# A change to a kernel

A Trainium2 kernel in Tile for eight cores. Each change is traced through the code before it is run; then its result is given, and at the end why.

## The inputs

From the reference program:

~~~python
D_MODEL = 1024
BATCH = 1
SEQ = 512
DEPTH = 1
PLE_DIM = 256
N_ATT_HEADS = 8
ATT_HEAD_DIM = 64
ATT_WIDTH = N_ATT_HEADS * ATT_HEAD_DIM
KV_RANK = 128
N_IDX_HEADS = 8
IDX_HEAD_DIM = 64
TOPK_MAX = 256
Q_BLOCK = 128
D_CONV = 512
CONV_GROUPS = 8
CONV_K = 3
D_FF = 2816
FFN_CONV_K = 3
N_BRANCHES = 2
LN_EPS = 1e-5
DEEPNORM_ALPHA = (2.0 * DEPTH) ** 0.25
DEEPNORM_BETA = (8.0 * DEPTH) ** -0.25
IN_SPLITS = (ATT_WIDTH, KV_RANK, N_IDX_HEADS * IDX_HEAD_DIM, IDX_HEAD_DIM, N_IDX_HEADS,
             D_CONV, D_CONV, D_CONV, D_MODEL, D_MODEL)
IN_WIDTH = sum(IN_SPLITS)
kernel_name = "hybrid_dsa_shortconv_convffn_deepnorm_ple"
~~~

The reference program's inputs, by name, type and shape, before any split over the cores:

~~~text
x: bfloat16 [1, 512, 1024]
p: bfloat16 [1, 1, 512, 256]
ln_emb_g: bfloat16 [1024]
ln_emb_b: bfloat16 [1024]
w_in: bfloat16 [1, 1024, 4808]
b_gate: bfloat16 [1, 2, 1024]
kv_norm_g: bfloat16 [1, 128]
w_uk: bfloat16 [1, 8, 128, 64]
w_uv: bfloat16 [1, 8, 128, 64]
k_idx_ln_g: bfloat16 [1, 64]
k_idx_ln_b: bfloat16 [1, 64]
mix_conv_w: bfloat16 [1, 3, 512]
mix_conv_b: bfloat16 [1, 512]
w_br_att: bfloat16 [1, 512, 1024]
w_br_conv: bfloat16 [1, 512, 1024]
w_o: bfloat16 [1, 1024, 1024]
ln1_g: bfloat16 [1, 1024]
ln1_b: bfloat16 [1, 1024]
w_ffn_up: bfloat16 [1, 1024, 5632]
ffn_conv_w: bfloat16 [1, 3, 5632]
ffn_conv_b: bfloat16 [1, 5632]
w_ffn_down: bfloat16 [1, 2816, 1024]
w_ple_gate: bfloat16 [1, 1024, 1024]
b_ple_gate: bfloat16 [1, 1024]
w_ple: bfloat16 [1, 256, 1024]
ln2_g: bfloat16 [1, 1024]
ln2_b: bfloat16 [1, 1024]
~~~

## The kernel

This version passes the check below. Parts that the changes do not touch are left out, as marked.

~~~python
import numpy as np
import ml_dtypes
from concourse import mybir
import concourse.bass as bass
from concourse.libnrt import PhysicalAddress
from concourse.replica_groups import get_dma_mask_from_physical, logical_to_physical_core_id
BF = mybir.dt.bfloat16
F32 = mybir.dt.float32
FH = mybir.dt.float16
ACTF = mybir.ActivationFunctionType
OP = mybir.AluOpType
AX = mybir.AxisListType
D = 1024
ALPHA = 2.0 ** 0.25
EPS = 1e-5
NEG = -1e30
RG = [list(range(8))]
def input_shard_spec():
    tok = ("core_a", "core_b", "hbm")
    return {
        "x": (None, tok, None),
        "p": (None, None, tok, None),
    }
def kernel(tc, ins, outs):
# ... lines 25 to 36 left out
    with tc.sbuf_pool(name="sb", bufs=1) as sb, tc.sbuf_pool(name="wk", bufs=2) as wk, \
            tc.psum_pool(name="ps", bufs=4) as psb, tc.psum_pool(name="pss", bufs=3) as pss, \
            tc.psum_pool(name="pst", bufs=1) as pst:
        def big(name):
            return psb.tile([128, 512], F32, name=name, tag="big")
        def small(name, shape=(128, 512), dt=F32):
            return pss.tile(list(shape), dt, name=name, tag="small")
        def tpt(name, shape, dt=BF):
            return pst.tile(list(shape), dt, name=name, tag="tp")
        def ld(o, i):
            return sp.dma_start(out=o, in_=i)
        H0 = sb.tile([128, 8, 512], FH, name="H0")
        KK = sb.tile([128, 8, 128], FH, name="KK")
        CC = sb.tile([128, 8, 64], FH, name="CC")
        GA = sb.tile([128, 8, 2, 64], BF, name="GA")
        CY = sb.tile([64, 8, 64], BF, name="CY")
        QL = sb.tile([128, 8, 64], FH, name="QL")
        H1 = [sb.tile([128, 8, w], BF, name=f"H1{j}") for j, w in enumerate((128, 128, 256))]
        H1k = lambda k: H1[min(k // 2, 2)][:, :, 64 * (k - 2 * min(k // 2, 2)):64 * (k - 2 * min(k // 2, 2)) + 64]
        EP = ((0, 2), (2, 5), (5, 8))
        E = [sb.tile([128, 8, 64 * (z - a)], BF, name=f"E{j}") for j, (a, z) in enumerate(EP)]
        OG = [sb.tile([64, 8, w], BF, name=f"OG{j}") for j, w in enumerate((256,) * 4)]
        with tc.collective(replica_groups=RG,
                           shared_outs=[t[:] for t in (H0, KK, CC, QL, GA, CY, *H1, *E, *OG)], sems=16) as cc, \
                tc.manual_schedule():
            sems = list(cc.sems)
            def gather(dst, src):
                s = sems.pop(0)
                inc = cc.remote_dma_broadcast_einops(dst[:], src, remote_sem=s, repeat="R p f -> S p R f")
                cc.wait_inc(s, inc, acquire=[dst[:]])
            def a2a(dst, src):
                s = sems.pop(0)
                inc = cc.remote_dma_broadcast_einops(dst, src, remote_sem=s, rearrange="R P S F -> S P R F")
                cc.wait_inc(s, inc, acquire=[dst])
            idf = sb.tile([128, 256], F32, name="idf")
            dve.memset(idf[:], 0.0)
            ib = sb.tile([128, 128], BF, name="ib")
# ... lines 74 to 76 left out
            wz = sb.tile([128, 512], BF, name="wz")
            dve.memset(wz[:], 0.0)
            half = sb.tile([128, 2], F32, name="half")
            dve.memset(half[:, 0:1], -0.5)
            dve.memset(half[:, 1:2], 0.5)
            def power(o, i, n, e):
                pool.tensor_tensor(out=o, in0=i, in1=half[0:n, e:e + 1], op=OP.pow)
            r8 = lambda v: v.rearrange("(k p) -> k p", p=128)
            row = lambda v: v.rearrange("(o d) -> o d", o=1)
            x_sb = sb.tile([64, D], BF, name="x_sb")
            ld(x_sb[:], ins["x"][0])
            PRa = sb.tile([16, 128], BF, name="PRa")
            act.dma_start(out=PRa[0:8, :], in_=r8(ins["ln_emb_g"][:]))
            ld(PRa[8:16, :], r8(ins["ln_emb_b"][:]))
            gbr = sb.tile([2, D], BF, name="gbr", tag="T5")
            wkq = sb.tile([128, 8, 712], BF, name="wkq", tag="WA")
            w_in = ins["w_in"][0].rearrange("(k p) c -> p k c", p=128)
            ld(wkq[:, :, 640:712], w_in[:, :, 1152:1224])
            ld(gbr[0:1, :], row(ins["ln_emb_g"][:]))
            ld(gbr[1:2, :], row(ins["ln_emb_b"][:]))
            PRb = sb.tile([32, 128], BF, name="PRb")
            dve.memset(PRb[:], 0.0)
# ... lines 99 to 101 left out
            for j in range(2):
                ld(wkq[:, 4 * j:4 * j + 4, 128:640], w_in[:, 4 * j:4 * j + 4, 640:1152])
            ld(wkq[:, :, 0:128], w_in[:, :, 512:640])
            mk_sb = sb.tile([128, 256], BF, name="mk_sb")
            ld(mk_sb[:], c_mk[bass.ds(pid, 1)].rearrange("o p s -> (o p) s"))
            warm = sb.tile([128, 1], F32, name="warm")
            dve.memset(warm[:], 0.0)
            act.activation(out=warm[:], in_=warm[:], func=ACTF.Tanh)
            r8x32 = lambda v: v.rearrange("p (r u) -> p r u", r=8)
            par = lambda v, h: v.rearrange("p (r a u) -> p a r u", r=8, a=2)[:, h]
            def keep_warm(n, alloc):
                d = alloc("wm") if n else None
                for _ in range(n):
                    pe.matmul(d[:], wz[:, 0:128], wz[:], start=True, stop=True)
            tpw = lambda name: tpt(name, [128, 512], F32)
            keep_warm(4, big)
            onec = sb.tile([128, 2], BF, name="onec")
            dve.memset(onec[:, 0:1], 1.0 / 1024.0)
            dve.memset(onec[:, 1:2], -1.0 / 1024.0)
            oner = sb.tile([1, 64], BF, name="oner")
            dve.memset(oner[:], 1.0)
            onef = sb.tile([64, 128], F32, name="onef")
            dve.memset(onef[:], 1.0)
            DL = sb.tile([65, 2, 64], FH, name="DL")
            dve.memset(DL[64:65, 0, :], 0.0)
            dve.memset(DL[64:65, 1, :], 1.0)
            INF = 3.0e38
            srt = sb.tile([128, 129], F32, name="srt")
            mn = sb.tile([128, 130], F32, name="mn")
            dve.memset(mn[:, 128:130], NEG * 0.1)
            fone = sb.tile([128, 1], BF, name="fone")
            dve.memset(fone[:], 1.0)
            dve.memset(srt[:, 0:1], INF)
            PQ = sb.tile([64, 128], BF, name="PQ")
            dve.memset(PQ[:], 0.0)
            PF = sb.tile([32, 352], BF, name="PF")
            dve.memset(PF[:], 0.0)
            qh = sb.tile([128, 4, 128], BF, name="qh")
            ql = sb.tile([128, 4, 128], BF, name="ql")
            dve.memset(qh[:], 0.0)
            dve.memset(ql[:], 0.0)
            mark = sb.tile([1, 4], BF, name="mark")
            cu = wk.tile([64, 514], FH, name="cu", tag="gu")
            pool.memset(cu[:, 0:2], 0.0)
            idh = sb.tile([128, 128], FH, name="idh")
            I2 = sb.tile([128, 64], BF, name="I2")
            dup = sb.tile([128, 2, 128], BF, name="dup")
# ... lines 149 to 152 left out
            st = sb.tile([64, 2, 6], F32, name="st")
# ... lines 154 to 160 left out
            PV = sb.tile([128, 16], F32, name="PV")
            act.copy(PV[:], tp[:])
            GBc = sb.tile([128, 8, 2], BF, name="GBc")
            act.copy(GBc[:], PV[:].rearrange("p (a k) -> p k a", a=2))
            xg = sb.tile([128, 8, 64], F32, name="xg", tag="T1")
            xh = sb.tile([128, 8, 64], BF, name="xh", tag="LNb")
            xl = sb.tile([128, 8, 64], BF, name="xl", tag="LNs")
# ... lines 168 to 170 left out
            mv = sb.tile([64, 2], F32, name="mv")
            dve.bn_aggr(out=mv[:], in_=st[:].rearrange("p a b -> p (a b)"))
            S2 = sb.tile([64, 2], F32, name="S2")
            v2 = sb.tile([64, 1], F32, name="v2")
            rs0 = sb.tile([64, 1], F32, name="rs0")
# ... lines 176 to 179 left out
            for j in range(2):
                dve.tensor_tensor(out=xl[:, K4[j]], in0=xg[:, K4[j]], in1=xh[:, K4[j]], op=OP.subtract)
            keep_warm(3, big)
            GB = sb.tile([2, 72], F32, name="GB")
            pgk = big("pgk")
# ... lines 185 to 191 left out
            R2 = sb.tile([2, 64], F32, name="R2")
            R2b = sb.tile([2, 2, 64], BF, name="R2b")
# ... lines 194 to 201 left out
            dgr = sb.tile([64, 64], F32, name="dgr")
            dve.tensor_scalar(out=dgr[:], in0=idf[0:64, 0:64], scalar1=rs0[:], scalar2=None, op0=OP.mult)
            mvv = sb.tile([64, 2], F32, name="mvv")
            st2 = sb.tile([64, 6], F32, name="st2")
            dve.bn_stats(out=st2[:], in_=pk[:, 0:64])
            wc = sb.tile([64, 8], F32, name="wc")
# ... lines 208 to 210 left out
            rs2 = sb.tile([64, 1], F32, name="rs2")
# ... lines 212 to 218 left out
            PVb = sb.tile([128, 32], F32, name="PVb")
            act.copy(PVb[:], tpb[:])
            col = lambda c: PVb[:, c:c + 1]
            rv = sb.tile([64, 1], F32, name="rv")
# ... lines 223 to 228 left out
            h0y = sb.tile([128, 8, 64], F32, name="h0y", tag="T2")
            h0f = sb.tile([128, 8, 64], F32, name="h0f", tag="HF")
            h0T = sb.tile([128, 8, 64], FH, name="h0T")
            yh = sb.tile([128, 8, 64], BF, name="yh")
            yl = sb.tile([128, 8, 64], BF, name="yl", tag="T3")
# ... lines 234 to 236 left out
            kn = sb.tile([64, 2, 64], F32, name="kn")
# ... lines 238 to 240 left out
            def q_mm(q, t, ks):
                for k in ks:
                    pe.matmul(pqs[t // 2][:, t % 2, :], wkq[:, k, 128 + 128 * t:256 + 128 * t], (yh, yl)[q][:, k, :],
                              start=(q + t % 2 + k == 0), stop=(q == 1 and t % 2 == 1 and k == 7))
            def q_evac(j):
                s2 = slice(2 * j, 2 * j + 2)
                for h in range(2):
                    a, z = 64 * h, 64 * h + 64
                    act.copy(qh[a:z, s2, a:z], pqs[j][a:z])
                for h in range(2):
                    a, z = 64 * h, 64 * h + 64
                    dve.tensor_tensor(out=ql[a:z, s2, a:z], in0=pqs[j][a:z], in1=qh[a:z, s2, a:z], op=OP.subtract)
            def yl_part(j):
                dve.tensor_tensor(out=yl[:, K4[j]], in0=h0y[:, K4[j]], in1=yh[:, K4[j]], op=OP.subtract)
# ... lines 255 to 262 left out
            kc = sb.tile([128, 2, 64], FH, name="kc")
            kf = sb.tile([128, 64], F32, name="kf")
# ... lines 265 to 270 left out
            RSb = sb.tile([128, 64], F32, name="RSb")
            act.copy(RSb[:], prb[:, 0:64])
            rsw = sb.tile([128, 1], F32, name="rsw")
            act.activation(out=rsw[:], in_=prb[:, 64:65], func=ACTF.Copy, scale=float(8 ** -0.5 * 64 ** -0.5))
            wsel = sb.tile([128, 4], F32, name="wsel")
            dve.tensor_scalar(out=wsel[0:64, :], in0=wc[:].rearrange("p (a b) -> p a b", b=2)[:, :, 0],
                              scalar1=rsw[0:64], scalar2=None, op0=OP.mult)
            dve.tensor_scalar(out=wsel[64:128, :], in0=prb[64:128, 72:80].rearrange("p (a b) -> p a b", b=2)[:, :, 1],
                              scalar1=rsw[64:128], scalar2=None, op0=OP.mult)
            for j in range(2):
                dve.tensor_tensor(out=h0f[:, K4[j]], in0=h0y[:, K4[j]], in1=RSb[:].unsqueeze(1).to_broadcast([128, 4, 64]), op=OP.mult)
                act.copy(h0T[:, K4[j]], h0f[:, K4[j]])
            gather(H0, h0T[:].rearrange("p k t -> p (k t)"))
            for j in range(2):
                for t in (2 * j, 2 * j + 1):
                    q_mm(0, t, range(4, 8))
                for t in (2 * j, 2 * j + 1):
                    q_mm(1, t, range(8))
                q_evac(j)
            held = [klast]
            def ldh(o, i):
                d = sp.dma_start(out=o, in_=i)
                if held:
                    tc.add_manual_dep(d.ins, held.pop().ins.name,
                                      mybir.DependencyInfo(mybir.DependencyClass.Sync, mybir.DependencyReason.DATA),
                                      reason="exchange first")
            wgt = sb.tile([128, 2, 8, 128], BF, name="wgt")
            wcx = sb.tile([128, 8, 2, 64], BF, name="wcx")
            wqb = sb.tile([128, 8, 2, 64], BF, name="wqb")
            wuk = sb.tile([128, 64], BF, name="wuk")
            wuv = sb.tile([128, 8, 64], BF, name="wuv")
            for j, c in enumerate((0, 1224)):
                ldh(wqb[:, :, j, :], w_in[:, :, bass.ds(pid * 64 + c, 64)])
            for j in range(2):
                ld(wcx[:, :, j, :], w_in[:, :, bass.ds(pid * 64 + (1736 + 512 * j), 64)])
            ld(wuk[:], ins["w_uk"][0][bass.ds(pid, 1)].rearrange("o r d -> (o r) d"))
            ld(PQ[40:42, :], ins["b_gate"][0][:, bass.ds(pid * 128, 128)])
            ld(PQ[42:45, 0:64], ins["mix_conv_w"][0][:, bass.ds(pid * 64, 64)])
            ld(PQ[45:46, 0:64], ins["mix_conv_b"][:, bass.ds(pid * 64, 64)])
            for j in range(2):
                ld(wgt[:, j], w_in[:, :, bass.ds(pid * 128 + (2760 + 1024 * j), 128)])
            for h in range(2):
                ld(PF[4 * h:4 * h + 3, :], ins["ffn_conv_w"][0][:, bass.ds(pid * 352 + 2816 * h, 352)])
                ld(PF[4 * h + 3:4 * h + 4, :], ins["ffn_conv_b"][:, bass.ds(pid * 352 + 2816 * h, 352)])
            ld(wuv[:], ins["w_uv"][0].rearrange("h r d -> r h d"))
            p_sb = sb.tile([64, 256], BF, name="p_sb")
            ld(p_sb[:], ins["p"][0, 0])
            wpl = sb.tile([128, 2, D], BF, name="wpl")
            ld(wpl[:], ins["w_ple"][0].rearrange("(k p) c -> p k c", p=128))
            Df = sb.tile([128, 4, 64], F32, name="Df")
            Dh = sb.tile([128, 4, 64], BF, name="Dh")
            Dl = sb.tile([128, 4, 64], BF, name="Dl")
            pool.tensor_tensor(out=Df[:], in0=I2[:].unsqueeze(1).to_broadcast([128, 4, 64]),
                               in1=wsel[:].unsqueeze(2).to_broadcast([128, 4, 64]), op=OP.mult)
            pool.tensor_copy(Dh[:], Df[:])
            pool.tensor_tensor(out=Dl[:], in0=Df[:], in1=Dh[:], op=OP.subtract)
            pool.tensor_copy(idh[:], idf[:, 0:128])
            for h in range(2):
                for j in range(2):
                    pool.tensor_copy(dup[:, h, 64 * j:64 * j + 64], ib[:, 64 * h:64 * h + 64])
            rh = sb.tile([128, 4, 512], BF, name="rh", tag="T5")
            rw = sb.tile([128, 4, 512], BF, name="rw", tag="T6")
            psc = small("psc", (128, 256))
            def raw(t):
                pr = big("pr")
                pe.matmul(pr[:], qh[:, t, :], kTs[0], start=True, stop=False)
                pe.matmul(pr[:], qh[:, t, :], kTs[1], start=False, stop=False)
                pe.matmul(pr[:], ql[:, t, :], kTs[0], start=False, stop=True)
                act.activation(out=rh[:, t, :], in_=pr[:], func=ACTF.Relu)
                dve.scalar_tensor_tensor(out=rw[:, t, :], in0=pr[:], scalar=0.0, in1=rh[:, t, :], op0=OP.max, op1=OP.subtract)
            def hsum(t, lo):
                for h in range(2):
                    o = r8x32(psc[64 * h:64 * h + 64, :])
                    if lo:
                        pe.matmul(o, Dh[:, t, :], par(rw[:, t, :], h), start=False, stop=(t == 3))
                    else:
                        pe.matmul(o, Dh[:, t, :], par(rh[:, t, :], h), start=False, stop=False)
                        pe.matmul(o, Dl[:, t, :], par(rh[:, t, :], h), start=False, stop=False)
            for t in range(4):
                raw(t)
            for h in range(2):
                pe.matmul(r8x32(psc[64 * h:64 * h + 64, :]), ib[:, 64 * h:64 * h + 64], r8x32(mk_sb[:]), start=True, stop=False)
            for t in range(4):
                hsum(t, 0)
                if t:
                    hsum(t - 1, 1)
            hsum(3, 1)
            pkc = tpt("pkc", [64, 128], F32)
            for k in range(8):
                pe.matmul(pkc[:], h0T[:, k, :], wkq[:, k, 0:128], start=(k == 0), stop=(k == 7))
            sqj = sb.tile([64, 128], BF, name="sqj")
            ms = sb.tile([64, 1], F32, name="ms")
            act.activation(out=sqj[:], in_=pkc[:], func=ACTF.Square, scale=128.0 ** -0.5, accum_out=ms[:])
            mse = sb.tile([64, 1], F32, name="mse")
            pool.tensor_scalar(out=mse[:], in0=ms[:], scalar1=EPS, scalar2=None, op0=OP.add)
            rc = sb.tile([64, 1], F32, name="rc")
            power(rc[:], mse[:], 64, 0)
            cn = sb.tile([64, 128], FH, name="cn")
            act.activation(out=cn[:], in_=pkc[:], func=ACTF.Copy, scale=rc[:])
            sc = sb.tile([128, 256], F32, name="sc")
            nx = [wk.tile([128, 256], F32, name="nxt") for _ in range(2)]
            def largest(r):
                dve.max(out=srt[:, 1 + 8 * r:9 + 8 * r], in_=(nx[(r + 1) % 2] if r else psc)[:])
            def strike(r):
                dve.match_replace(out=nx[r % 2][:], in_to_replace=srt[:, 1 + 8 * r:9 + 8 * r],
                                  in_values=(nx[(r + 1) % 2] if r else psc)[:], imm_value=-INF)
            NR = 11
            for r in range(NR):
                largest(r)
                if r < NR - 1:
                    strike(r)
                if r == 0:
                    act.copy(sc[:], psc[:])
            def after(i):
                held.append(pool.memset(mark[:, i:i + 1], 0.0))
            pcx, pcb = big("pcx"), big("pcb")
            for k in range(8):
                pe.matmul(pcb[:], wqb[:, k].rearrange("p a c -> p (a c)"), H0[:, :, 64 * k:64 * k + 64], start=(k == 0), stop=(k == 7))
            tpc = tpt("tpc", [128, 64], FH)
            pe.transpose(tpc[:], cn[:], idh[0:64, 0:64])
            cc_ = sb.tile([128, 64], FH, name="ccT")
            act.copy(cc_[:].rearrange("p (a u) -> p a u", a=2), tpc[:].rearrange("p (u a) -> p a u", a=2))
            gather(CC, cc_[:])
            wukT = sb.tile([64, 128], BF, name="wukT")
            tp = small("tpuk", (64, 128), BF)
            pe.transpose(tp[:], wuk[:], ib[:])
            act.copy(wukT[:], tp[:])
            qa = wk.tile([64, 512], FH, name="qa", tag="ua0")
            act.copy(qa[:], pcb[0:64, :])
            gsc = sb.tile([128, 1], F32, name="gsc")
            act.activation(out=gsc[:], in_=col(2), func=ACTF.Copy, scale=0.125)
            pql = small("pql")
            for k in range(8):
                pe.matmul(pcx[:], wcx[:, k].rearrange("p a c -> p (a c)"), H0[:, :, 64 * k:64 * k + 64],
                          start=(k == 0), stop=(k == 7))
                if k == 3:
                    pe.matmul(pql[:], wukT[:], qa[:], start=True, stop=True)
            qs = wk.tile([128, 512], FH, name="qs", tag="ua1")
            act.activation(out=qs[:], in_=pql[:], func=ACTF.Copy, scale=gsc[:])
            a2a(QL[:], qs[:].rearrange("p (s t) -> p s t", s=8))
            after(0)
            wbc = sb.tile([64, 8, D], BF, name="wbc", tag="WC")
            wbv = ins["w_br_conv"][0].rearrange("(k p) c -> p k c", p=64)
            for j in range(2):
                ldh(wbc[:, 4 * j:4 * j + 4], wbv[:, 4 * j:4 * j + 4])
            wo = sb.tile([128, 8, D], BF, name="wo")
            wov = ins["w_o"][0].rearrange("(k p) c -> p k c", p=128)
            ld(wo[:, 0:2], wov[:, 0:2])
            cvb = wk.tile([64, 512], F32, name="cvb", tag="sg")
            act.copy(cvb[:], pcb[64:128, :])
            cvc = wk.tile([64, 512], F32, name="cvc", tag="ua0")
            act.copy(cvc[:], pcx[0:64, :])
            cvx = wk.tile([64, 512], F32, name="cvx", tag="ua1")
            act.copy(cvx[:], pcx[64:128, :])
            pool.tensor_tensor(out=cu[:, 2:514], in0=cvc[:], in1=cvx[:], op=OP.mult)
            PW = sb.tile([128, 64], F32, name="PW")
            PC = sb.tile([128, 3, 32], F32, name="PC")
            tp = small("tpPQ", (128, 64), BF)
            pe.transpose(tp[:], PQ[:], ib[0:64, 0:64])
            act.copy(PW[:], tp[:])
            hb = sb.tile([128, 2], F32, name="hb")
            act.activation(out=hb[:], in_=PW[:, 40:42], func=ACTF.Copy, scale=0.5)
            dgc = sb.tile([64, 3, 64], FH, name="dgc")
            for j in range(3):
                act.activation(out=dgc[:, j, :], in_=idf[0:64, 0:64], func=ACTF.Copy, scale=PW[0:64, 42 + j:43 + j])
            gs = sb.tile([128, 8, 2, 64], BF, name="gs")
            def gate(j, ks=range(8), pg=None):
                pg = pg or small("pg")
                for k in ks:
                    pe.matmul(pg[:], wgt[:, j, k, :], H0[:, :, 64 * k:64 * k + 64], start=(k == 0), stop=(k == 7))
                return pg
            def gate_act(j, pg):
                gt = wk.tile([128, 512], BF, name="gt")
                act.activation(out=gt[:], in_=pg[:], func=ACTF.Tanh, scale=0.5, bias=hb[:, j:j + 1])
                pool.tensor_scalar(out=gs[:, :, j, :], in0=gt[:].rearrange("p (s t) -> p s t", s=8),
                                   scalar1=0.5, scalar2=0.5, op0=OP.mult, op1=OP.add)
            gate_act(0, gate(0))
            pg1 = gate(1, range(2))
            pcv = big("pcv")
            for j in range(3):
                pe.matmul(pcv[0:64, :], dgc[:, j, :], cu[:, j:j + 512], start=(j == 0), stop=(j == 2))
            ca = wk.tile([64, 512], F32, name="ca", tag="ua0")
            act.activation(out=ca[:], in_=pcv[0:64, :], func=ACTF.Identity, bias=PW[0:64, 45:46])
            cy = sb.tile([64, 512], BF, name="cy")
            pool.tensor_tensor(out=cy[:], in0=ca[:], in1=cvb[:], op=OP.mult)
            a2a(CY[:], cy[:].rearrange("p (s t) -> p s t", s=8))
            after(1)
            wba = sb.tile([128, 4, D], BF, name="wba", tag="WD")
            wav = ins["w_br_att"][0].rearrange("(k p) c -> p k c", p=128)
            for j in range(2):
                ldh(wba[:, 2 * j:2 * j + 2], wav[:, 2 * j:2 * j + 2])
            gate(1, range(2, 6), pg1)
            thr = sb.tile([128, 1], F32, name="thr")
            mb = sb.tile([128, 256], BF, name="mb")
            def threshold(lo, hi, sw):
                n = hi - lo + 1
                for h in range(2):
                    dve.tensor_copy(sw[64 * h:64 * h + 64, 0:n], srt[64 - 64 * h:128 - 64 * h, 128 - lo:(127 - hi if hi < 128 else None):-1])
                dve.tensor_tensor(out=mn[:, 129 - n:129], in0=srt[:, lo:hi + 1], in1=sw[:, 0:n], op=OP.min)
                dve.tensor_reduce(out=thr[:], in_=mn[:, 129 - n:130], axis=AX.X, op=OP.max)
            def mask():
                dve.tensor_scalar(out=mb[:], in0=sc[:], scalar1=thr[:], scalar2=NEG, op0=OP.is_lt, op1=OP.mult)
            threshold(128 - 8 * NR, 8 * NR, nx[(NR - 1) % 2])
            fl = sb.tile([128, 1], BF, name="fl")
            dve.tensor_tensor(out=fl[:], in0=srt[:, 8 * NR:8 * NR + 1], in1=thr[:], op=OP.is_gt)
            pfl = small("pfl", (1, 1))
            pe.matmul(pfl[:], fl[:], fone[:], start=True, stop=True)
            gate(1, range(6, 8), pg1)
            gate_act(1, pg1)
            a2a(GA[:].rearrange("p r j t -> p r (j t)"), gs[:].rearrange("p s j t -> p s (j t)"))
            after(2)
            for j in range(1, 4):
                ldh(wo[:, 2 * j:2 * j + 2], wov[:, 2 * j:2 * j + 2])
            mask()
            fli = sb.tile([1, 1], mybir.dt.int32, name="fli")
            dve.tensor_copy(fli[:], pfl[:])
            more = nc.values_load(fli[0:1, 0:1], engines=[mybir.EngineType.DVE], min_val=0, max_val=128)
            with tc.If(more > 0):
                strike(NR - 1)
                for r in range(NR, 16):
                    largest(r)
                    if r < 15:
                        strike(r)
                threshold(0, 128, nx[1])
                mask()
            cN = sb.tile([128, 4, 128], FH, name="cN")
            tp = small("tpcn", (128, 4, 128), FH)
            for r in range(8):
                pe.transpose(tp[64 * (r % 2):64 * (r % 2) + 64, r // 2, :], CC[:, r, :], idh[:])
            act.copy(cN[:], tp[:])
            pls = []
            for t in range(4):
                pl = big("pl")
                pe.matmul(pl[:], QL[:, 2 * t:2 * t + 2, :].rearrange("p h q -> p (h q)"), cTa, start=True, stop=False)
                pls.append(pl)
            GL = sb.tile([65, D], BF, name="GL")
            ld(GL[0:64, :], ins["ln1_g"][:].to_broadcast([64, D]))
            ld(GL[64:65, :], ins["ln1_b"][:])
            bpg = sb.tile([1, D], BF, name="bpg")
            ld(bpg[:], ins["b_ple_gate"][:])
            wup = sb.tile([128, 2, 8, 352], BF, name="wup", tag="WA")
            wupv = ins["w_ffn_up"][0].rearrange("(k p) c -> p k c", p=128)
            for j in range(2):
                for q in range(2):
                    ld(wup[:, j, 4 * q:4 * q + 4],
                       wupv[:, 4 * q:4 * q + 4, bass.ds(pid * 352 + 2816 * j, 352)])
            wpg = sb.tile([128, 8, D], BF, name="wpg", tag="WC")
            wpgv = ins["w_ple_gate"][0].rearrange("(k p) c -> p k c", p=128)
            ld(wpg[:, :, 0:256], wpgv[:, :, 0:256])
            PT = sb.tile([128, 4, 512], FH, name="PT", tag="T5")
            pos = {}
            olT = sb.tile([128, 8, 64], BF, name="olT")
            pats = {}
            atT = sb.tile([128, 4, 64], BF, name="atT")
            nms, exs, sms, dgs = [], [], [], []
            def att_max(t):
                for h in range(2):
                    pe.matmul(par(pls[t][:], h), dup[:, h, :], r8x32(mb[:]), start=False, stop=(h == 1))
                nm = sb.tile([128, 1], F32, name=f"nm{t}")
                dve.tensor_reduce(out=nm[:], in_=pls[t][:], axis=AX.X, op=OP.max, negate=True)
                ex = sb.tile([128, 512], FH, name=f"ex{t}")
                sm = sb.tile([128, 1], F32, name=f"sm{t}")
                act.activation(out=ex[:], in_=pls[t][:], func=ACTF.Exp, bias=nm[:], accum_out=sm[:])
                exs.append(ex)
                sms.append(sm)
            def att_recip(t, eng):
                ri = sb.tile([128, 1], F32, name=f"ri{t}")
                dve.reciprocal(out=ri[:], in_=sms[t][:])
                dg = sb.tile([128, 128], FH, name=f"dg{t}")
                eng.tensor_scalar(out=dg[:], in0=ib[:], scalar1=ri[:], scalar2=1.0, op0=OP.mult, op1=OP.mult)
                dgs.append(dg)
            def att_pp(t, eng):
                pp = big("pp")
                for c in range(4):
                    pe.matmul(pp[:, 128 * c:128 * c + 128], exs[t][:, 128 * c:128 * c + 128], dgs[t][:], start=True, stop=True)
                if eng is act:
                    act.copy(PT[:, t, :], pp[:])
                else:
                    dve.tensor_copy(PT[:, t, :], pp[:])
            def att_out(t):
                if t % 2 == 0:
                    pos[t // 2] = big("po")
                po = pos[t // 2]
                q = 128 * (t % 2)
                for c in range(4):
                    pe.matmul(po[:, q:q + 128], cN[:, c, :], PT[:, t, 128 * c:128 * c + 128],
                              start=(c == 0), stop=(c == 3))
            def att_val(j):
                o = olT[:, 4 * j:4 * j + 4, :].rearrange("p h q -> p (h q)")
                if j == 0:
                    act.activation(out=o, in_=pos[j][:, 0:256], func=ACTF.Copy, scale=col(2))
                else:
                    dve.tensor_scalar(out=o, in0=pos[j][:, 0:256], scalar1=col(2), scalar2=None, op0=OP.mult)
                pats[j] = small("pat", (128, 2, 64))
            def att_val_mm(j):
                for h in range(4 * j, 4 * j + 4):
                    q0 = 64 * (h % 2)
                    pe.matmul(pats[j][q0:q0 + 64, h // 2 - 2 * j, :], wuv[:, h, :], olT[:, h, :], start=True, stop=True)
            pbcs = [small("pbc", (128, 4, 64)) for _ in range(2)]
            gcs = sb.tile([128, 8, 64], F32, name="gcs", tag="T3")
            gcv = sb.tile([128, 8, 64], F32, name="gcv", tag="T4")
            def pbc_mm(ms):
                for m in ms:
                    for r in range(8):
                        pe.matmul(pbcs[m // 4][:, m % 4, :], wbc[:, r, 128 * m:128 * m + 128], CY[:, r, :], start=(r == 0), stop=(r == 7))
            def gate_conv(j):
                act.copy(gcs[:, K4[j]], pbcs[j][:])
                pool.tensor_tensor(out=gcv[:, K4[j]], in0=gcs[:, K4[j]], in1=GA[:, K4[j], 1, :], op=OP.mult)
            for t in range(4):
                att_max(t)
                if t == 2:
                    att_recip(0, pool)
            att_recip(1, pool)
            pbc_mm(range(6))
            att_recip(2, pool)
            att_pp(0, dve)
            att_recip(3, dve)
            gate_conv(0)
            keep_warm(1, tpw)
            att_pp(1, act)
            keep_warm(1, tpw)
            att_pp(2, dve)
            att_pp(3, act)
            att_out(0)
            att_out(1)
            att_val(0)
            att_out(2)
            att_out(3)
            att_val(1)
            att_val_mm(0)
            act.copy(atT[:, 0:2], pats[0][:])
            pbc_mm(range(6, 8))
            att_val_mm(1)
            dve.tensor_copy(atT[:, 2:4], pats[1][:])
            gate_conv(1)
            pbas = [tpt("pba", [128, 4, 64], F32), big("pba")[:, 0:256].rearrange("p (m t) -> p m t", m=4)]
            def pba_mm(j, ks):
                for m in range(4):
                    for k in ks:
                        pe.matmul(pbas[j][:, m, :], wba[:, k, 512 * j + 128 * m:512 * j + 128 * m + 128], atT[:, k, :],
                                  start=(m + k == 0), stop=(m == 3 and k == 3))
            for ks in (range(2), range(2, 4)):
                for j in range(2):
                    pba_mm(j, ks)
            mg1 = sb.tile([128, 8, 64], F32, name="mg1", tag="T1")
            mgT = sb.tile([128, 8, 64], BF, name="mgT")
            pwos = [small("pwo", (128, 4, 64)) for _ in range(2)]
            def pwo_mm(j, ks):
                for m in range(4):
                    for k in ks:
                        pe.matmul(pwos[j][:, m, :], wo[:, k, 512 * j + 128 * m:512 * j + 128 * m + 128], mgT[:, k, :],
                                  start=(m + k == 0), stop=(m == 3 and k == 7))
            tp = small("tpp", (128, 2, 64), BF)
            for k in range(2):
                pe.transpose(tp[:, k, :], p_sb[:, 128 * k:128 * k + 128], ib[0:64, 0:64])
            pTs = sb.tile([128, 2, 64], BF, name="pTs")
            act.copy(pTs[:], tp[:])
            tp = small("tpPF", (128, 3, 32), BF)
            for i in range(3):
                w = 128 if i < 2 else 96
                pe.transpose(tp[0:w, i, :], PF[:, 128 * i:128 * i + w], ib[0:32, 0:32])
            PCv = lambda a, b: (PC[0:(128 if b <= 2 else 96), a:b])
            for a, b in ((0, 2), (2, 3)):
                w = 128 if b <= 2 else 96
                act.copy(PC[0:w, a:b, 0:4], tp[0:w, a:b, 0:4])
                act.activation(out=PC[0:w, a:b, 4:8], in_=tp[0:w, a:b, 4:8], func=ACTF.Copy, scale=0.5)
            for j in range(2):
                K2 = [slice(4 * j + 2 * q, 4 * j + 2 * q + 2) for q in range(2)]
                for q in range(2):
                    dve.tensor_tensor(out=mg1[:, K2[q]], in0=pbas[j][:, 2 * q:2 * q + 2, :], in1=GA[:, K2[q], 0, :], op=OP.mult)
                for q in range(2):
                    dve.tensor_tensor(out=mgT[:, K2[q]], in0=mg1[:, K2[q]], in1=gcv[:, K2[q]], op=OP.add)
                if j == 0:
                    for q in range(2):
                        for h in range(2):
                            pwo_mm(h, range(2 * q, 2 * q + 2))
                else:
                    for h in range(2):
                        pwo_mm(h, range(4, 8))
            class LN:
                def __init__(self, name, gl):
                    self.n, self.gl = name, gl
                    self.y = sb.tile([128, 8, 64], F32, name=name + "y", tag="T2")
                    self.yb = sb.tile([128, 8, 64], BF, name=name + "yb", tag="LNb")
                    self.ysq = sb.tile([128, 8, 64], BF, name=name + "sq", tag="LNs")
                    self.pm = tpt(name + "pm", [64, 3], F32)
                def stats(self, j):
                    s = K4[j]
                    dve.tensor_copy(self.yb[:, s], self.y[:, s])
                    act.activation(out=self.ysq[:, s], in_=self.y[:, s], func=ACTF.Square)
                def stats_mm(self, warm=3):
                    keep_warm(warm, big)
                    for j in range(2):
                        for q, t in ((0, self.yb), (1, self.ysq)):
                            for k in range(4 * j, 4 * j + 4):
                                pe.matmul(self.pm[:, 2 * q:2 + q], t[:, k, :], onec[:, 0:2 - q], start=(q + k == 0), stop=(q == 1 and k == 7))
                def rstd(self):
                    n, s = self.n, self.pm
                    v = sb.tile([64, 2], F32, name=n + "v")
                    dve.tensor_scalar(out=v[:, 0:1], in0=s[:, 0:1], scalar1=s[:, 1:2], scalar2=s[:, 2:3], op0=OP.mult, op1=OP.add)
                    dve.tensor_scalar(out=v[:, 1:2], in0=v[:, 0:1], scalar1=EPS, scalar2=EPS, op0=OP.add, op1=OP.max)
                    self.rm = sb.tile([64, 1], F32, name=n + "rm")
                    power(self.rm[:], v[:, 1:2], 64, 0)
                def coef(self, fill):
                    n = self.n
                    self.rstd()
                    dve.tensor_scalar(out=DL[0:64, 0, :], in0=ib[0:64, 0:64], scalar1=self.rm[:], scalar2=None, op0=OP.mult)
                    dve.tensor_scalar(out=DL[0:64, 1, :], in0=ib[0:64, 0:64], scalar1=self.rm[:], scalar2=self.pm[:, 1:2],
                                      op0=OP.mult, op1=OP.mult)
                    self.ab = []
                    fill()
                    for j in range(2):
                        ab = big(n + "ab")
                        for k in range(4):
                            c = 512 * j + 128 * k
                            pe.matmul(ab[:, 128 * k:128 * k + 128], self.gl[:, c:c + 128],
                                      DL[:].rearrange("p a t -> p (a t)"), start=True, stop=True)
                        self.ab.append(ab[:].rearrange("p (k a t) -> p k a t", k=4, a=2))
                    self.z = sb.tile([128, 8, 64], F32, name=n + "z", tag="T3")
                def mul(self, j):
                    dve.tensor_tensor(out=self.z[:, K4[j]], in0=self.y[:, K4[j]], in1=self.ab[j][:, :, 0, :], op=OP.mult)
                def add(self, j, o):
                    return dve.tensor_tensor(out=o[:, K4[j]], in0=self.z[:, K4[j]], in1=self.ab[j][:, :, 1, :], op=OP.add)
            plv = sb.tile([128, 8, 64], F32, name="plv")
            def ple_value():
                ppl = small("ppl", (128, 8, 64))
                for m in range(8):
                    for k in range(2):
                        pe.matmul(ppl[:, m, :], wpl[:, k, 128 * m:128 * m + 128], pTs[:, k, :], start=(k == 0), stop=(k == 1))
                act.activation(out=plv[:], in_=ppl[:], func=ACTF.Copy, scale=0.5)
                keep_warm(4, big)
                return plv
            l1 = LN("l1", GL)
            for j in range(2):
                dve.scalar_tensor_tensor(out=l1.y[:, K4[j]], in0=h0f[:, K4[j]], scalar=ALPHA, in1=pwos[j][:], op0=OP.mult, op1=OP.add)
                act.activation(out=l1.ysq[:, K4[j]], in_=l1.y[:, K4[j]], func=ACTF.Square)
            for j in range(2):
                dve.tensor_copy(l1.yb[:, K4[j]], l1.y[:, K4[j]])
            l1.stats_mm()
            l1.coef(ple_value)
            keep_warm(3, tpw)
            h1T = sb.tile([128, 8, 64], BF, name="h1T")
            h1f = sb.tile([128, 8, 64], F32, name="h1f")
            def l1_mul(k, n):
                dve.tensor_tensor(out=l1.z[:, k:k + n], in0=l1.y[:, k:k + n], in1=l1.ab[k // 4][:, k % 4:k % 4 + n, 0, :], op=OP.mult)
            def l1_add(k, n):
                held.append(dve.tensor_tensor(out=h1T[:, k:k + n], in0=l1.z[:, k:k + n], in1=l1.ab[k // 4][:, k % 4:k % 4 + n, 1, :], op=OP.add))
                gather(H1[k // 2], h1T[:, k:k + n].rearrange("p k t -> p (k t)"))
            l1_mul(0, 2)
            l1_mul(2, 2)
            l1_add(0, 2)
            l1_add(2, 2)
            l1_mul(4, 4)
            l1_add(4, 4)
            for j in range(2):
                l1.add(j, h1f)
            wdn = sb.tile([128, 3, D], BF, name="wdn", tag="WB")
            for i in range(3):
                w = 128 if i < 2 else 96
                ldh(wdn[0:w, i], ins["w_ffn_down"][0][bass.ds(pid * 352 + i * 128, w), :])
            for q in range(2):
                ldh(wpg[:, 4 * q:4 * q + 4, 256:1024], wpgv[:, 4 * q:4 * q + 4, 256:1024])
            gb2 = sb.tile([64, 2, D], BF, name="gb2", tag="T5")
            ld(gb2[:, 0], ins["ln2_g"][:].to_broadcast([64, D]))
            ld(gb2[:, 1], ins["ln2_b"][:].to_broadcast([64, D]))
            pgt = sb.tile([128, 8, 64], F32, name="pgt", tag="T4")
            res = sb.tile([128, 8, 64], F32, name="res", tag="HF")
            def ple(m0, n):
                ppg = small("ppg", (128, n, 64))
                c = [128 * (m0 + m) for m in range(n)]
                for m in range(n):
                    pe.matmul(ppg[:, m, :], bpg[:, c[m]:c[m] + 128], oner[:], start=(m == 0), stop=False)
                for m in range(n):
                    for k in range(8):
                        pe.matmul(ppg[:, m, :], wpg[:, k, c[m]:c[m] + 128], h1T[:, k, :], start=False, stop=(m == n - 1 and k == 7))
                ms = slice(m0, m0 + n)
                act.activation(out=pgt[:, ms], in_=ppg[:], func=ACTF.Tanh, scale=0.5)
                dve.scalar_tensor_tensor(out=plv[:, ms], in0=pgt[:, ms], scalar=1.0, in1=plv[:, ms], op0=OP.add, op1=OP.mult)
                dve.scalar_tensor_tensor(out=res[:, ms], in0=h1f[:, ms], scalar=ALPHA, in1=plv[:, ms], op0=OP.mult, op1=OP.add)
            ple(0, 2)
            fT = sb.tile([128, 3, 512], BF, name="fT", tag="T6")
            W3 = (128, 128, 96)
            pus, uas = {}, {}
            def up_mm(i, h, ks):
                w = W3[i]
                if (i, h) not in pus:
                    pus[i, h] = big("pu")
                for k in ks:
                    pe.matmul(pus[i, h][0:w, :], wup[:, h, k, 128 * i:128 * i + w],
                              H1k(k), start=(k == 0), stop=(k == 7))
            def up_evac(i, h):
                w, r, pu = W3[i], 4 * h, pus[i, h]
                ua = wk.tile([128, 512], F32, name=f"ua{h}")
                act.activation(out=ua[0:w, :], in_=pu[0:w, :], func=ACTF.Identity, scale=PC[0:w, i, r + 2:r + 3], bias=PC[0:w, i, r + 3:r + 4])
                uas[i, h] = ua
            def up_tap(i, h, d):
                w, r, pu, ua = W3[i], 4 * h + 2 - d, pus[i, h], uas[i, h]
                dve.scalar_tensor_tensor(out=ua[0:w, d:512], in0=pu[0:w, 0:512 - d], scalar=PC[0:w, i, r:r + 1],
                                         in1=ua[0:w, d:512], op0=OP.mult, op1=OP.add)
            def up_gate(i):
                w = W3[i]
                sg = wk.tile([128, 512], F32, name="sg")
                act.activation(out=sg[0:w, :], in_=uas[i, 0][0:w, :], func=ACTF.Tanh, scale=0.5)
                gu = wk.tile([128, 512], F32, name="gu")
                if i < 2:
                    pool.tensor_tensor(out=gu[0:w, :], in0=uas[i, 0][0:w, :], in1=sg[0:w, :], op=OP.mult)
                    pool.tensor_tensor(out=gu[0:w, :], in0=gu[0:w, :], in1=uas[i, 0][0:w, :], op=OP.add)
                else:
                    dve.scalar_tensor_tensor(out=gu[0:w, :], in0=sg[0:w, :], scalar=1.0, in1=uas[i, 0][0:w, :],
                                             op0=OP.add, op1=OP.mult)
                return gu
            def up_fin(i, gu):
                w = W3[i]
                dve.tensor_tensor(out=fT[0:w, i, :], in0=gu[0:w, :], in1=uas[i, 1][0:w, :], op=OP.mult)
# ... lines 785 to 799 left out
            D2a = sb.tile([128, 4096], BF, name="D2a", tag="WD")
            D2 = [D2a[:, 512 * a:512 * z].rearrange("p (s m t) -> p s m t", s=8, t=64) for a, z in EP]
            pds = {}
            def down_mm(m, iis):
                if m not in pds:
                    pds[m] = (big, big, small, small, small, tpw, big, big)[m]("pd")
                for i in iis:
                    w = W3[i]
                    pe.matmul(pds[m][:], wdn[0:w, i, 128 * m:128 * m + 128], fT[0:w, i, :], start=(i == 0), stop=(i == 2))
            def down_ev(m):
                j = next(j for j, (a, z) in enumerate(EP) if m < z)
                o = D2[j][:, :, m - EP[j][0], :]
                src = pds[m][:].rearrange("p (s t) -> p s t", s=8)
                if m == 7:
                    act.copy(o[:, 0:4], src[:, 0:4])
                    dve.tensor_copy(o[:, 4:8], src[:, 4:8])
                elif m % 2 == 0:
                    act.copy(o, src)
                else:
                    dve.tensor_copy(o, src)
# ... lines 820 to 824 left out
            for j, (a, z) in enumerate(EP):
                for m in range(a, z):
                    down_mm(m, (1, 2) if m == 7 else (2,))
                    down_ev(m)
                a2a(E[j][:], D2[j].rearrange("p s m t -> p s (m t)"))
            l2 = LN("l2", None)
            yT = [big("yT") for _ in range(2)]
            def to_rows(j):
                for k in range(4 * j, 4 * j + 4):
                    pe.transpose(yT[j][0:64, 128 * (k - 4 * j):128 * (k - 4 * j) + 128], l2.y[:, k, :], idf[:, 0:128])
            def merge(j):
                a, z = EP[j]
                pf = small("pf", (128, z - a, 64))
                for r in range(8):
                    pe.matmul(pf[:].rearrange("p m t -> p (m t)"), ib[:], E[j][:, r, :], start=(r == 0), stop=(r == 7))
                dve.tensor_tensor(out=l2.y[:, a:z], in0=res[:, a:z], in1=pf[:], op=OP.add)
                act.activation(out=l2.ysq[:, a:z], in_=l2.y[:, a:z], func=ACTF.Square)
                dve.tensor_copy(l2.yb[:, a:z], l2.y[:, a:z])
# ... lines 843 to 851 left out
            orow = sb.tile([64, D], BF, name="orow", tag="T4")
            ov = out[0].rearrange("(r q) c -> q r c", q=64)
            QC = [(256 * q, 256 * q + 256) for q in range(4)]
            ot = [sb.tile([64, 512], F32, name="ot", tag=("T1", "T3")[j]) for j in range(2)]
            def centre(a, z):
                j = a // 512
                dve.scalar_tensor_tensor(out=ot[j][:, a - 512 * j:z - 512 * j], in0=yT[j][0:64, a - 512 * j:z - 512 * j],
                                         scalar=l2.pm[:, 1:2], in1=gb2[:, 0, a:z], op0=OP.add, op1=OP.mult)
# ... lines 860 to 866 left out
            so = [sems.pop(0) for _ in QC]
            for arm in tc.SwitchCoreId([mybir.EngineType.Pool, mybir.EngineType.SP], n=128):
                me = arm.logical % 8
                phys = [logical_to_physical_core_id(arm.logical - me + r, arm.node_id_4) for r in range(8)]
                mask = [get_dma_mask_from_physical(ph, phys[0]) for ph in phys]
                to = PhysicalAddress.from_phys(phys[0], node_id=arm.node_id_4)
                for j, (a, z) in enumerate(QC):
                    cc.remote_dma(OG[j][:, me, :], orow[:, a:z], remote_sem=so[j],
                                  pid=to.pnc, routing_id=to.rid, dma_engine_mask=mask[me])
                if me == 0:
                    for j, (a, z) in enumerate(QC):
                        cc.wait_inc(so[j], sum(bin(m).count("1") for m in mask), acquire=[OG[j][:]])
                        sp.dma_start(out=ov[:, :, a:z], in_=OG[j][:])
~~~

## The check

Each version is built for the chip and then run in the instruction-level simulator with its race detector on. The run must end, and the outputs must be finite and agree with the reference within bounds. A version can fail by a data race, a semaphore race, a deadlock, NaN or inf, wrong values, a read of memory that it has not written, or a refusal by the build. The simulator fills memory that was never written with NaN and refuses most reads of bytes that still belong to an earlier tile. Tile gives a tile its slot at its first write; tiles of one tag take their slots in the order in which the code first writes them, while other ready work may be reordered; a deadlock over slots is found when the kernel is built.

## Change 1, to the kernel above

~~~diff
--- before.py
+++ after.py
@@ -415,7 +415,8 @@
                 ldh(wbc[:, 4 * j:4 * j + 4], wbv[:, 4 * j:4 * j + 4])
             wo = sb.tile([128, 8, D], BF, name="wo")
             wov = ins["w_o"][0].rearrange("(k p) c -> p k c", p=128)
-            ld(wo[:, 0:2], wov[:, 0:2])
+            for j in range(2):
+                ld(wo[:, 2 * j:2 * j + 2], wov[:, 2 * j:2 * j + 2])
             cvb = wk.tile([64, 512], F32, name="cvb", tag="sg")
             act.copy(cvb[:], pcb[64:128, :])
             cvc = wk.tile([64, 512], F32, name="cvc", tag="ua0")
@@ -459,7 +460,8 @@
             wav = ins["w_br_att"][0].rearrange("(k p) c -> p k c", p=128)
             for j in range(2):
                 ldh(wba[:, 2 * j:2 * j + 2], wav[:, 2 * j:2 * j + 2])
-            gate(1, range(2, 6), pg1)
+            ld(wo[:, 4:6], wov[:, 4:6])
+            gate(1, range(2, 4), pg1)
             thr = sb.tile([128, 1], F32, name="thr")
             mb = sb.tile([128, 256], BF, name="mb")
             def threshold(lo, hi, sw):
@@ -475,12 +477,6 @@
             dve.tensor_tensor(out=fl[:], in0=srt[:, 8 * NR:8 * NR + 1], in1=thr[:], op=OP.is_gt)
             pfl = small("pfl", (1, 1))
             pe.matmul(pfl[:], fl[:], fone[:], start=True, stop=True)
-            gate(1, range(6, 8), pg1)
-            gate_act(1, pg1)
-            a2a(GA[:].rearrange("p r j t -> p r (j t)"), gs[:].rearrange("p s j t -> p s (j t)"))
-            after(2)
-            for j in range(1, 4):
-                ldh(wo[:, 2 * j:2 * j + 2], wov[:, 2 * j:2 * j + 2])
             mask()
             fli = sb.tile([1, 1], mybir.dt.int32, name="fli")
             dve.tensor_copy(fli[:], pfl[:])
@@ -581,14 +577,19 @@
                 if t == 2:
                     att_recip(0, pool)
             att_recip(1, pool)
-            pbc_mm(range(6))
+            gate(1, range(4, 8), pg1)
+            gate_act(1, pg1)
+            a2a(GA[:].rearrange("p r j t -> p r (j t)"), gs[:].rearrange("p s j t -> p s (j t)"))
+            after(2)
+            ldh(wo[:, 6:8], wov[:, 6:8])
+            pbc_mm(range(4))
             att_recip(2, pool)
             att_pp(0, dve)
             att_recip(3, dve)
             gate_conv(0)
-            keep_warm(1, tpw)
+            pbc_mm((4,))
             att_pp(1, act)
-            keep_warm(1, tpw)
+            pbc_mm((5,))
             att_pp(2, dve)
             att_pp(3, act)
             att_out(0)
~~~

### Trace

1. The diff, hunk by hunk.
   - Hunk 1: `wo[:, 0:2]` becomes a loop over j that loads `wo[:, 0:2]` and `wo[:, 2:4]` on SP.
   - Hunk 2: after the two `ldh(wba...)`, `ld(wo[:, 4:6], ...)` is added. `gate(1, range(2, 6), pg1)` shrinks to `range(2, 4)`. It touches `pg1`, tag "small".
   - Hunk 3: the rest of gate 1, `gate_act(1, pg1)`, the GA exchange, `after(2)` and three `wo` loads leave the place before `mask()`. `pg1` now lives across the `tc.If` and the attention maxima.
   - Hunk 4: after `att_recip(1, pool)` come `gate(1, range(4, 8), pg1)`, `gate_act`, the GA exchange, `after(2)`, `ldh(wo[:, 6:8])` and `pbc_mm(range(4))`. Each of two `keep_warm(1, tpw)` becomes `pbc_mm((4,))` or `pbc_mm((5,))`.

2. Coverage of `wo`. The loop gives columns of k 0:2 (j=0) and 2:4 (j=1), then 4:6, then 6:8. All eight k are written. The source slices of `wov` match. The readers are `pwo_mm(h, range(2*q, 2*q+2))` for k 0..3 and `pwo_mm(h, range(4, 8))`, all later in the code. `wo` has a tag of its own in a one-slot pool and is created once, so there is no slot question. Closed.

3. The `held` list. `after(1)` appends the marker and `ldh(wba[:, 0:2])` pops it; j=1 finds the list empty. The added `ld` does not touch it. `after(2)` appends and `ldh(wo[:, 6:8])` pops it. The next append is in `l1_add`, and the list is empty there as before. The manual edge runs from a Pool memset to a later SP DMA, so it points forward. Closed.

4. Accumulation in `pg1`. `gate` gives start only at k=0 and stop only at k=7. The trips are now k=0,1, then k=2,3, then k=4..7: eight products, each once. Could another start clear the bits of its bank in between? The Trainium skill's PSUM page states that a first matmul clears bits over its whole 2 KiB bank on the quadrants written. Between k=3 and k=4 the PE writes `pfl`, `tpcn`, the four `pl` tiles and their mask products. `pg1` is [128, 512] fp32, exactly 2048 bytes per partition, one bank, and it is not released until `gate_act` reads it. Live tiles are padded to banks of their own, so no other start reaches it. The `tc.If` body holds only DVE work on SBUF: `strike`, `largest`, `threshold`, `mask`. Closed by the distinct banks.

5. Slots of "small", three of them. First writes in code order: psc, tpuk, pql, tpPQ, pg of gate 0, pg1, pfl, tpcn, pbc0, pbc1, pat0, pat1. Does the longer life of `pg1` starve a tile that must come before its release?
   - At `pfl`: pg1 is held, and gate 0's tile is released by its Tanh read. `psc` has its last reads at r=0 and in `act.copy(sc[:], psc[:])`.
   - At `tpcn`: pg1 and pfl are held at most, so one slot remains once gate 0's tile is read. `pfl` needs only `dve.tensor_copy(fli[:], pfl[:])`.
   - Between `tpcn` and the end of gate 1, no new small tile is first written. `pbcs` are created earlier, but creation takes no slot; `pbc_mm` does, and it now follows `gate_act(1, pg1)`.
   - pbc0, pbc1 and pat0 then take three slots, those of pfl, tpcn and pg1. Even a strict rotation gives pg1 slot 2, pfl 0, tpcn 1, pbc0 2, pbc1 0, pat0 1, each predecessor finished earlier in the code.
   - pat1 is first written in `att_val_mm(1)`, after `act.copy(atT[:, 0:2], pats[0][:])` and after `gate_conv(0)` has read pbc0. Closed.

6. Slots of "big" and "tp". The four `pl` fill "big"; `pg1` is not among them, so gate 1 can finish while they are live. `att_pp(0)` takes a slot after Exp 0 has read pl0, as before. Removing two `wm` tiles from "tp" leaves tpc followed by pba; nobody reads `wm`. Closed.

7. The SP queue. `ld(wpg[:, :, 0:256], ...)` uses tag "WC", the slot of `wbc`, whose last read is `pbc_mm(range(6, 8))`. In code order that load now precedes `ldh(wo[:, 6:8])`. If SP holds in order, `wo[:, 6:8]` cannot start until `pbc_mm(range(6, 8))` is done. Does that product wait for `wo[:, 6:8]`? On PE, before it, come att_max, gate 1, pbc m=0..5, att_pp, att_out and `att_val_mm(0)`. None reads `wo`. The first reader of k=6,7 is `pwo_mm(h, range(4, 8))`, after it. The wait is long but has an end.

8. The GA exchange beside that stall. Would the GA transfer be needed before `pbc_mm(range(6, 8))`? Its readers are `gate_conv(0)`, `gate_conv(1)` and the `mg1` products. `gate_conv(0)` blocks Pool at `pool.tensor_tensor(... in1=GA...)`, but `att_recip(2, pool)` is ahead of it and `att_recip(3, dve)` is on DVE. The ACT part, `act.copy(gcs...)`, does not need GA. So PE reaches m=6,7 without GA, even if the wait for GA sits on SP behind the `wpg` load. If the wait sits on Pool instead, `att_recip(2, pool)` is held, and the send must not be behind SP. The engine of the send is inside the collective builder and is not printed. The `mark` memset on Pool, used with the reason "exchange first", and Pool in the switch beside `cc.remote_dma` both point to Pool for sends. Pool then sends after `gs` is ready, before any wait, on every core, so no cycle between cores appears either.

9. The chain to the send. `gate_act(1)` needs PE products k=4..7, with `wgt` and `H0` long present; ACT does Tanh after four Exps whose inputs are earlier PE work; Pool writes `gs[:, :, 1, :]` after two `tensor_scalar` that need DVE reciprocals. Nothing there waits on GA. Exp and Tanh are both in one activation set by the Trainium skill's ScalarE page. `gt` has two buffers. Pool reads only SBUF here. `hb` is written before gate 0. Closed.

10. Semaphores. `sems.pop(0)` still runs KK, H0, CC, QL, CY, GA, then H1: the moved exchange has no other pop between its old and new places. GA keeps a semaphore of its own, and each core writes it once. Its source `gs` is not rewritten. Closed.

11. The pbc split. `pbc_mm(range(4))` fills all of `pbcs[0]` (m//4 = 0) before `gate_conv(0)` reads it. m=4, m=5, then 6 and 7 fill `pbcs[1]` before `gate_conv(1)`. Each m finishes its eight r before the next start in that bank, so a cleared bit harms no open sum. Cleared bits leave data in place. Eight m, each once. `wbc` and `CY` are earlier writes. Closed.

12. `mask()` and `fli` move up relative to gate 1; they read `sc`, `thr` and `pfl`, written above them. `threshold` precedes `fl`. No SBUF tile is added, so space is unchanged.

13. Weighing. No certain fault was found. The riskiest new access is `ldh(wo[:, 6:8])` together with the GA exchange behind the `wpg` load that waits for `wbc`. It closes because `pbc_mm(range(6, 8))` depends on neither `wo[:, 6:8]` nor, with sends on Pool, the GA data. The second risk, `pg1` kept open, closes because `pbc_mm(range(4))` follows `gate_act(1, pg1)`. The forecast is a pass, with the remaining doubt on a deadlock through the unprinted collective.

Verdict before the run: it passes the check (chance of passing: 86 in 100).

### Result

The version passed the check.

## Why change 1 passed

A near version read memory that it had not written, or went out of bounds:

~~~text
concourse.bass_interp.WorkerFailure: Worker process crashed during simulation: 2 (exit code 1)
Worker 2 raised RuntimeError: Attempt to read data for sbuf tensor mb_661 (id: 120) accessed memory that's uninitialized
~~~

From that version to this one:

~~~diff
--- before.py
+++ after.py
@@ -478,4 +478,16 @@
             pfl = small("pfl", (1, 1))
             pe.matmul(pfl[:], fl[:], fone[:], start=True, stop=True)
+            mask()
+            fli = sb.tile([1, 1], mybir.dt.int32, name="fli")
+            dve.tensor_copy(fli[:], pfl[:])
+            more = nc.values_load(fli[0:1, 0:1], engines=[mybir.EngineType.DVE], min_val=0, max_val=128)
+            with tc.If(more > 0):
+                strike(NR - 1)
+                for r in range(NR, 16):
+                    largest(r)
+                    if r < 15:
+                        strike(r)
+                threshold(0, 128, nx[1])
+                mask()
             cN = sb.tile([128, 4, 128], FH, name="cN")
             tp = small("tpcn", (128, 4, 128), FH)
@@ -571,16 +583,4 @@
             after(2)
             ldh(wo[:, 6:8], wov[:, 6:8])
-            mask()
-            fli = sb.tile([1, 1], mybir.dt.int32, name="fli")
-            dve.tensor_copy(fli[:], pfl[:])
-            more = nc.values_load(fli[0:1, 0:1], engines=[mybir.EngineType.DVE], min_val=0, max_val=128)
-            with tc.If(more > 0):
-                strike(NR - 1)
-                for r in range(NR, 16):
-                    largest(r)
-                    if r < 15:
-                        strike(r)
-                threshold(0, 128, nx[1])
-                mask()
             pbc_mm(range(4))
             att_recip(2, pool)
~~~

The place that could most easily break is the order of the mask and the attention maxima. `att_max(t)` multiplies with `r8x32(mb[:])`, and the only writer of `mb` is `mask()`, which writes all 128 by 256 elements. Change 1 pulls the rest of gate 1 and the GA exchange out from in front of `mask()` and puts them behind the `att_max` loop. It leaves `mask()`, `fli` and the whole `tc.If` in front, so both the unconditional write and the conditional rewrite precede the first read.

The near version carried that block down as well, between `ldh(wo[:, 6:8], wov[:, 6:8])` and `pbc_mm(range(4))`. Its run stopped on a read of `mb_661`, uninitialized. The message names no instruction; the reader is likely the `dup` product in `att_max(0)`. Tile's own waits can only order a read behind a write that the code has already made. That rule follows from the code, and the message shows its result.

The moved gate closes too. `pg1` keeps its own bank from k=0 to k=7, and `pbc_mm(range(4))` first needs a "small" slot after `gate_act(1, pg1)`. `pbcs[0]` gets m=0..3 before `gate_conv(0)`, and m=4..7 all come before `gate_conv(1)`. `wo` is loaded for all eight k before `pwo_mm`.

The trace in hindsight. The forecast was right. Steps 4, 5, 7 and 11 closed the real risks of the moved gate: bank, slots, the SP queue and the split products. The gap is step 12: it lists what `mask()` reads but not who reads `mb`, so the order that the near version broke was never checked, and step 13 ranks other accesses as riskiest. Step 8 rested on a guess about which engine sends and which waits. The settled rule removes the wait half: `cc.wait_inc` as called here for `GA` holds no engine, and later accesses to `GA` on this core wait, first the Pool multiply in `gate_conv(0)`. The pass settles the deadlock doubt for build and simulator. A chip run is not run.

To carry over. When work is moved past a loop of readers, list each buffer those readers take (here `mb` in `att_max`) and check that its writer, and any conditional rewrite, still stands before the first read. Then check that an accumulator left open across the loop keeps its bank and starves no later tile of its tag.
